# A change to a kernel

A Trainium2 kernel in Tile. Each change is traced through the code before it is run; then its result is given, and at the end why.

## The inputs

From the reference program:

~~~python
D_MODEL = 1024
BATCH = 1
SEQ = 1024
DEPTH = 1
CHUNK = 64
D_MIX = D_MODEL
N_MIXERS = 4
GROUP_W = D_MIX // N_MIXERS
POOL_CH = GROUP_W
POOL_WINDOWS = (2, 4, 8, 16)
POOL_GROUPS = len(POOL_WINDOWS)
POOL_GROUP_CH = POOL_CH // POOL_GROUPS
SGU_CH = GROUP_W
SGU_HEADS = 4
SGU_HEAD_CH = SGU_CH // SGU_HEADS
SGU_BLOCK = 128
SCONV_CH = GROUP_W
SCONV_WIDTH = 3
SSD_INNER = GROUP_W
SSD_HEADDIM = 64
SSD_HEADS = SSD_INNER // SSD_HEADDIM
SSD_GROUPS = 2
SSD_STATE = 128
SSD_CONV = 4
SSD_CHUNK = CHUNK
SSD_BC = SSD_GROUPS * SSD_STATE
SSD_CONV_CH = SSD_INNER + 2 * SSD_BC
IN_COLS = POOL_CH + 2 * SGU_CH + 3 * SCONV_CH + 2 * SSD_INNER + 2 * SSD_BC + SSD_HEADS
D_FF = ((8 * D_MODEL + 3 * 256 - 1) // (3 * 256)) * 256
EPS = 1e-6
kernel_name = 'hybrid_parallel_head_group_streaming_encoder'
_first_inputs = setup_inputs
_narrow_inputs = setup_inputs
~~~

The reference program's inputs, by name, type and shape:

~~~text
x: float32 [1, 1024, 1024]
norm_mix_g: float32 [1, 1024]
w_in: float32 [1, 1024, 2564]
pool_w: float32 [1, 4, 64, 64]
pool_b: float32 [1, 256]
pool_scale: float32 [1, 256]
sgu_ln_g: float32 [1, 256]
sgu_ln_b: float32 [1, 256]
sgu_w: float32 [1, 4, 128, 128]
sgu_b: float32 [1, 4, 128]
sconv_w: float32 [1, 3, 256]
ssd_conv_w: float32 [1, 4, 768]
ssd_conv_b: float32 [1, 768]
ssd_dt_bias: float32 [1, 4]
ssd_a_log: float32 [1, 4]
ssd_d: float32 [1, 4]
ssd_norm_g: float32 [1, 256]
w_out: float32 [1, 1024, 1024]
norm_ffn_g: float32 [1, 1024]
w_gate: float32 [1, 1024, 2816]
w_up: float32 [1, 1024, 2816]
w_down: float32 [1, 2816, 1024]
final_norm_g: float32 [1024]
~~~

## The kernel

This version passes the check below. Parts that the changes do not touch are left out, as marked.

~~~python
from contextlib import ExitStack
import concourse.bass as bass
import concourse.tile as tile
from concourse import mybir
from concourse.masks import make_identity
from concourse._compat import with_exitstack
F32 = mybir.dt.float32
F32R = mybir.dt.float32r
I32 = mybir.dt.int32
AF = mybir.ActivationFunctionType
ALU = mybir.AluOpType
P = 128
S = 1024
D = 1024
NK = D // P
NB = S // P
HS = 512
DFF = 2816
NF = DFF // P
EPS = 1e-6
WK = 1040
NH = 4
C_GMIX, C_GFFN, C_GFIN = 0, 8, 16
C_PB, C_PS = 24, 26
C_SCW = 28
C_CW = 34
C_CB = 58
C_NG = 64
C_SGUB = 66
C_INV = 70
NPAR = C_INV + 32
R_LG, R_LB, R_DTB, R_ALOG, R_D = 0, 256, 512, 516, 520
NROW = 524
@with_exitstack
def encoder_kernel(ctx, tc, xT, w_t, w_z, w_vd, w_u, pool_w, sgu_wT, par, row, w_out, w_gate, w_up, w_down, gfin, out):
    nc = tc.nc
    V = nc.vector
    PSUM = bass.MemoryType.PSUM
    const = ctx.enter_context(tc.tile_pool(name="const", bufs=1))
    hl = ctx.enter_context(tc.tile_pool(name="hl", bufs=1))
    acts = ctx.enter_context(tc.tile_pool(name="acts", bufs=8))
    part = const.tile([P, NPAR], F32, name="part")
    nc.sync.dma_start(out=part, in_=par)
    ident = const.tile([P, P], F32, name="ident")
    make_identity(nc, ident)
    tri = const.tile([P, P], F32, name="tri")
    nc.gpsimd.memset(tri, 1.0)
    nc.gpsimd.affine_select(out=tri, in_=tri, compare_op=ALU.is_ge, fill=0.0, base=0,
                            pattern=[[1, P]], channel_multiplier=-1)
    ones = const.tile([P, P], F32, name="ones")
    nc.gpsimd.memset(ones, 1.0)
    warm = const.tile([P, 1], F32, name="warm")
    nc.scalar.activation(out=warm, in_=ones[:, 0:1], func=AF.Square)
    def pc(c):
        return part[:, c:c + 1]
    def rsqrt(pool, x, n, tag):
        y = pool.tile([P, n], F32, name=f"rs_y_{tag}", tag=f"rs_y{n}", bufs=2)
        t = pool.tile([P, n], F32, name=f"rs_t_{tag}", tag=f"rs_t{n}", bufs=2)
        yi, xi = y.bitcast(I32), x.bitcast(I32)
        V.tensor_scalar(out=yi, in0=xi, scalar1=1, scalar2=None, op0=ALU.arith_shift_right)
        V.tensor_scalar(out=yi, in0=yi, scalar1=-1.0, scalar2=float(0x5F3759DF), op0=ALU.mult, op1=ALU.add)
        for _ in range(3):
            V.tensor_tensor(out=t, in0=y, in1=y, op=ALU.mult)
            V.scalar_tensor_tensor(out=t, in0=t, scalar=-0.5, in1=x, op0=ALU.mult, op1=ALU.mult)
            V.scalar_tensor_tensor(out=y, in0=t, scalar=1.5, in1=y, op0=ALU.add, op1=ALU.mult)
        return y
    def mm3(ps, whi, wlo, xhi, xlo, start, stop, skip=False):
        nc.tensor.matmul(ps, whi, xhi, start=start, stop=False, skip_group_check=skip)
        nc.tensor.matmul(ps, whi, xlo, start=False, stop=False, skip_group_check=skip)
        nc.tensor.matmul(ps, wlo, xhi, start=False, stop=stop, skip_group_check=skip)
    def split(src, hi, lo, scale=None, eng=None):
        if scale is None:
            nc.scalar.copy(out=hi, in_=src)
            (eng or V).tensor_tensor(out=lo, in0=src, in1=hi.bitcast(F32), op=ALU.subtract)
        else:
            nc.scalar.mul(out=hi, in_=src, mul=scale)
            V.scalar_tensor_tensor(out=lo, in0=src, scalar=scale, in1=hi.bitcast(F32),
                                   op0=ALU.mult, op1=ALU.subtract)
    def hl_tiles(k, name):
        hi = hl.tile([P, S], F32R, name=f"{name}_hi{k}", tag=f"hi{k}")
        lo = hl.tile([P, S], F32R, name=f"{name}_lo{k}", tag=f"lo{k}")
        return hi, lo
    def inv_rms(pool, psp, tag, qs, name):
        n = qs[0].shape[1] // P
        ps = psp.tile([P, 512], F32, name=f"ps_ss_{name}", tag=tag)
        for b in range(n):
            for i, q in enumerate(qs):
                nc.tensor.matmul(ps[:, b:b + 1], q[:, b * P:(b + 1) * P], ones[:, 0:1],
                                 start=(i == 0), stop=(i == len(qs) - 1))
        ms = pool.tile([P, n], F32, name=f"ms_{name}", tag=f"ms{n}", bufs=2)
        V.tensor_scalar(out=ms, in0=ps[:, :n], scalar1=1.0 / D, scalar2=EPS, op0=ALU.mult, op1=ALU.add)
        return rsqrt(pool, ms, n, name)
    def rows_by_dma(pool, psp, tag, rn, n, out, name):
        pt = psp.tile([P, 512], F32, name=f"ps_rt_{name}", tag=tag)
        nc.tensor.transpose(pt[0:n, 0:P], rn, ident)
        t = pool.tile([n, P], F32, name=f"rt_{name}", tag=f"rt{n}")
        V.tensor_copy(out=t, in_=pt[0:n, 0:P])
        dr = tc.dram_tile([1, n * P], F32, name=f"rd_{name}")
        nc.sync.dma_start(out=dr.rearrange("o (b s) -> (o b) s", b=n), in_=t)
        nc.sync.dma_start(out=out, in_=dr.to_broadcast([P, n * P]))
    mix = [acts.tile([P, S], F32, name=f"mix{i}", tag="act") for i in range(8)]
    with ExitStack() as a:
        wk = a.enter_context(tc.tile_pool(name="wk", bufs=5))
        whl = a.enter_context(tc.tile_pool(name="whl", bufs=4))
        wraw = a.enter_context(tc.tile_pool(name="wraw", bufs=2))
        bt = a.enter_context(tc.tile_pool(name="bt", bufs=1))
        sb = a.enter_context(tc.tile_pool(name="sb", bufs=1))
        psm = a.enter_context(tc.tile_pool(name="psm", bufs=5, space=PSUM))
        pss = a.enter_context(tc.tile_pool(name="pss", bufs=3, space=PSUM))
        def load_w(src, n, name, cuts=None):
            raw = wraw.tile([P, WK], F32, name=f"wr_{name}", tag="wraw")[:, :n]
            nc.sync.dma_start(out=raw, in_=src)
            hi = whl.tile([P, WK], F32R, name=f"wh_{name}", tag="whi")[:, :n]
            lo = whl.tile([P, WK], F32R, name=f"wl_{name}", tag="wlo")[:, :n]
            for c in cuts or (slice(0, n),):
                split(raw[:, c], hi[:, c], lo[:, c])
            return hi, lo
        def nat_weights(src, n, name):
            return [load_w(src[:, j * 4:(j + 1) * 4, :], 4 * n, f"{name}{j}") for j in range(2)]
        rB = bt.tile([P, S], F32, name="rB")
        vnt = bt.tile([P, NB, 256], F32, name="vnt")
        yzt = bt.tile([P, NB, 256], F32, name="yzt")
        xh, xl = [], []
        qa = [rB, yzt[:, 0:4, :].rearrange("p b c -> p (b c)")]
        first_w = None
        for k in range(NK):
            x = mix[k]
# ... lines 128 to 135 left out
        for k in range(NK):
            x = mix[k]
            q = qa[k % 2] if k < 2 else wk.tile([P, WK], F32, name=f"sq{k}", tag="wk")[:, :S]
# ... lines 139 to 141 left out
        rowt = bt.tile([P, NROW], F32, name="rowt")
        nc.sync.dma_start(out=rowt, in_=row.to_broadcast([P, NROW]))
        wTs = bt.tile([P, NH, P], F32, name="wTs")
        nc.sync.dma_start(out=wTs, in_=sgu_wT)
        nc.gpsimd.memset(wTs[64:128, :, 0:64], 0.0)
        pw = bt.tile([P, 2, P], F32, name="pw")
# ... lines 148 to 151 left out
        def proj_T(i, w_=None):
            hi, lo = w_ or load_w(w_t[i], S, f"t{i}")
            ps = [psm.tile([P, HS], F32, name=f"pt{i}_{h}", tag="mm") for h in range(2)]
            for k in range(NK):
                ks = slice(k * P, (k + 1) * P)
                for w1, x1, first, last in ((hi, xh, True, False), (hi, xl, False, False), (lo, xh, False, True)):
                    for h in range(2):
                        nc.tensor.matmul(ps[h], w1[:, ks], x1[k][:, h * HS:(h + 1) * HS],
                                         start=(k == 0 and first), stop=(k == NK - 1 and last))
            return ps
        def evac(ps, out):
            for h in range(2):
                hs = slice(h * HS, (h + 1) * HS)
                V.tensor_tensor(out=out[:, hs], in0=ps[h], in1=rB[:, hs], op=ALU.mult)
        def causal_conv(pre, taps, c0, out):
            nc.scalar.mul(out=out, in_=pre[:, 0:S], mul=pc(c0))
            for t in range(1, taps):
                V.scalar_tensor_tensor(out=out, in0=pre[:, t:t + S], scalar=pc(c0 + t), in1=out,
                                       op0=ALU.mult, op1=ALU.add)
        def proj_N(ws, n, b, name):
            ps = psm.tile([P, HS], F32, name=f"pn_{name}{b}", tag="mm")
            bs = slice(b * P, (b + 1) * P)
            for k in range(NK):
                hi, lo = (w_[:, (k % 4) * n:(k % 4 + 1) * n] for w_ in ws[k // 4])
                mm3(ps[:, :n], xh[k][:, bs], xl[k][:, bs], hi, lo, k == 0, k == NK - 1)
            return ps
        xbc = []
        def ssd_input(i, ps=None):
            ps = ps or proj_T(i)
            pre = wk.tile([P, WK], F32, name=f"pre{i}", tag="wk")
            nc.gpsimd.memset(pre[:, 0:3], 0.0)
            evac(ps, pre[:, 3:3 + S])
            c = wk.tile([P, WK], F32, name=f"cv{i}", tag="wk")[:, :S]
            causal_conv(pre, 4, C_CW + 4 * i, c)
            o = mix[6 + i] if i < 2 else bt.tile([P, S], F32, name=f"xbc{i}")
            nc.scalar.activation(out=o, in_=c, func=AF.Silu, bias=pc(C_CB + i))
            xbc.append(o)
        dt = sb.tile([P, NB, NH], F32, name="dt")
        vn = [vnt[:, b, :] for b in range(NB)]
        mv = sb.tile([P, NB, 2], F32, name="mv")
        first = proj_T(0, first_w)
        pv = [proj_N(wv, 260, b, "v") for b in range(2)]
        rn = inv_rms(sb, pss, "sm", qa, "x")
        for b in range(NB):
# ... lines 196 to 201 left out
            st = sb.tile([P, 6], F32, name=f"st{b}", tag="st", bufs=2)
# ... lines 203 to 206 left out
        mvr = sb.tile([P, NB], F32, name="mvr")
        V.tensor_scalar(out=mvr, in0=mv[:, :, 1], scalar1=EPS, scalar2=None, op0=ALU.add)
# ... lines 209 to 215 left out
        def small(name):
            return sb.tile([P, NB * NH], F32, name=name)
        dtf = dt.rearrange("p b h -> p (b h)")
        e, z, z2, pl, delta, da = (small(n) for n in ("sp_e", "sp_z", "sp_z2", "sp_p", "delta", "da"))
        V.scalar_tensor_tensor(out=e, in0=dtf, scalar=-1.0, in1=dtf, op0=ALU.mult, op1=ALU.min)
        nc.scalar.activation(out=e, in_=e, func=AF.Exp)
        V.tensor_scalar(out=z, in0=e, scalar1=2.0, scalar2=None, op0=ALU.add)
        V.reciprocal(out=z, in_=z)
        V.tensor_tensor(out=z, in0=z, in1=e, op=ALU.mult)
        V.tensor_tensor(out=z2, in0=z, in1=z, op=ALU.mult)
        V.tensor_scalar(out=pl, in0=z2, scalar1=1.0 / 17, scalar2=None, op0=ALU.mult)
        for m in (15, 13, 11, 9, 7, 5, 3):
            V.scalar_tensor_tensor(out=pl, in0=pl, scalar=1.0 / m, in1=z2, op0=ALU.add, op1=ALU.mult)
        V.scalar_tensor_tensor(out=pl, in0=pl, scalar=1.0, in1=z, op0=ALU.add, op1=ALU.mult)
        V.tensor_scalar(out=e, in0=dtf, scalar1=0.0, scalar2=None, op0=ALU.max)
        V.scalar_tensor_tensor(out=delta, in0=pl, scalar=2.0, in1=e, op0=ALU.mult, op1=ALU.add)
        av = sb.tile([P, NH], F32, name="av")
        nc.scalar.activation(out=av, in_=rowt[:, R_ALOG:R_ALOG + 4], func=AF.Exp)
        V.scalar_tensor_tensor(out=da.rearrange("p (b h) -> p b h", h=NH),
                               in0=delta.rearrange("p (b h) -> p b h", h=NH), scalar=-1.0,
                               in1=av.unsqueeze(1).to_broadcast([P, NB, NH]), op0=ALU.mult, op1=ALU.mult)
        acs, ea, te, dec, dte = (small(n) for n in ("acs", "ea", "te", "dec", "dte"))
        last = sb.tile([P, P], F32, name="last")
        V.tensor_copy(out=last, in_=ident[:, P - 1:P].to_broadcast([P, P]))
        ps = pss.tile([P, 512], F32, name="ps_acs", tag="sm")
        nc.tensor.matmul(ps[:, 0:32], tri, da, start=True, stop=True)
        V.tensor_copy(out=acs, in_=ps[:, 0:32])
        ps2 = pss.tile([P, 512], F32, name="ps_end", tag="sm")
        nc.tensor.matmul(ps2[:, 0:32], last, acs, start=True, stop=True)
        nc.scalar.activation(out=dec, in_=ps2[:, 0:32], func=AF.Exp)
        V.tensor_tensor(out=te, in0=ps2[:, 0:32], in1=acs, op=ALU.subtract)
        nc.scalar.activation(out=te, in_=te, func=AF.Exp)
        nc.scalar.activation(out=ea, in_=acs, func=AF.Exp)
        V.tensor_tensor(out=dte, in0=delta, in1=te, op=ALU.mult)
        ps3 = pss.tile([P, 512], F32, name="ps_acsT", tag="sm")
        nc.tensor.transpose(ps3[0:32, 0:P], acs, ident)
        acsT = sb.tile([32, P], F32, name="acsT")
        V.tensor_copy(out=acsT, in_=ps3[0:32, 0:P])
# ... lines 254 to 263 left out
        ss = sb.tile([P, NB * 2], F32, name="ss")
        yz = [yzt[:, b, :] for b in range(NB)]
        def per_head(t, b):
            return t[:, b * NH:(b + 1) * NH].unsqueeze(2).to_broadcast([P, NH, 64])
        def heads(t):
            return t.rearrange("p (h c) -> p h c", h=NH)
        def ssd_block(b, prev):
            bs = slice(b * P, (b + 1) * P)
            E = sb.tile([P, NH, P], F32, name=f"E{b}", tag="E", bufs=2)
# ... lines 273 to 277 left out
            pt = pss.tile([P, 512], F32, name=f"pt_x{b}", tag="sm")
# ... lines 279 to 281 left out
            xb = sb.tile([P, 512], F32, name=f"xb{b}", tag="xb", bufs=2)
            nc.scalar.copy(out=xb, in_=pt)
            pg = pss.tile([P, 512], F32, name=f"pg{b}", tag="sm")
            for g in range(2):
                nc.tensor.matmul(pg[:, g * P:(g + 1) * P], bT[g][:, bs], cT[g][:, bs], start=True, stop=True)
            Gm = sb.tile([P, 2, P], F32, name=f"Gm{b}", tag="Gm", bufs=1)
# ... lines 288 to 291 left out
            xd = sb.tile([P, 256], F32, name=f"xd{b}", tag="xd", bufs=1)
            xe = sb.tile([P, 256], F32, name=f"xe{b}", tag="xe", bufs=1)
            V.tensor_tensor(out=heads(xd), in0=heads(xb[:, 0:256]), in1=per_head(delta, b), op=ALU.mult)
            V.tensor_tensor(out=heads(xe), in0=heads(xb[:, 0:256]), in1=per_head(dte, b), op=ALU.mult)
            py = pss.tile([P, 512], F32, name=f"py{b}", tag="sm")
# ... lines 297 to 307 left out
            if prev is not None:
                yo = sb.tile([P, 256], F32, name=f"yo{b}", tag="yo", bufs=1)
# ... lines 310 to 312 left out
            for g in range(2):
                jk = sb.tile([P, P], F32, name=f"jk{b}{g}", tag="jk", bufs=1)
                nc.scalar.activation(out=jk, in_=y[:, g * P:(g + 1) * P], func=AF.Square,
                                     accum_out=ss[:, 2 * b + g:2 * b + g + 1])
            if b < NB - 1:
                pst = pss.tile([P, 512], F32, name=f"pst{b}", tag="sm")
# ... lines 319 to 321 left out
                new = sb.tile([P, 256], F32, name=f"prev{b}", tag="prev", bufs=2)
# ... lines 323 to 329 left out
        def ssd_end():
            V.tensor_scalar(out=ss, in0=ss, scalar1=1.0 / P, scalar2=EPS, op0=ALU.mult, op1=ALU.add)
            rs = rsqrt(sb, ss, NB * 2, "y")
            for b0 in range(0, NB, 2):
                pt = pss.tile([P, 512], F32, name=f"pty{b0}", tag="sm")
# ... lines 335 to 344 left out
        def gating(wu, b0):
            pt = pss.tile([P, 512], F32, name=f"ptb{b0}", tag="sm")
            for b in (b0, b0 + 1):
                pm = pss.tile([P, 512], F32, name=f"pm{b}", tag="sm")
# ... lines 349 to 351 left out
                mb = sb.tile([P, 256], F32, name=f"mb{b}", tag="mb", bufs=2)
# ... lines 353 to 362 left out
        def pooling(t):
            ps = proj_T(6 + t)
            xp = wk.tile([P, WK], F32, name=f"pp{t}", tag="wk")
# ... lines 366 to 368 left out
            for n, w in enumerate((2, 4) if t == 0 else (2, 4, 8, 16)):
                nxt = wk.tile([P, WK], F32, name=f"ps{t}_{w}", tag="wk")
# ... lines 371 to 384 left out
            for h in range(2):
                pq = pss.tile([P, 512], F32, name=f"pq{t}{h}", tag="sm")
# ... lines 387 to 390 left out
        def conv_c(t):
            gate_c[t] = wk.tile([P, WK], F32, name=f"cc{t}", tag="wk")[:, :S]
            evac(proj_T(8 + 3 * t), gate_c[t])
        def conv_h(t):
            cc = gate_c[t]
            ch = wk.tile([P, WK], F32, name=f"ch{t}", tag="wk")
            nc.gpsimd.memset(ch[:, 0:2], 0.0)
            evac(proj_T(9 + 3 * t), ch[:, 2:2 + S])
            V.tensor_tensor(out=ch[:, 2:2 + S], in0=ch[:, 2:2 + S], in1=cc, op=ALU.mult)
            causal_conv(ch, 3, C_SCW + 3 * t, cc)
            nc.gpsimd.tensor_tensor(out=cc, in0=cc, in1=rB, op=ALU.mult)
        def conv_b(t):
            ps = proj_T(10 + 3 * t)
            for h in range(2):
                hs = slice(h * HS, (h + 1) * HS)
                V.tensor_tensor(out=mix[4 + t][:, hs], in0=ps[h], in1=gate_c[t][:, hs], op=ALU.mult)
        wu = nat_weights(w_u, 256, "u")
        fill = [lambda: (gating(wu, 0), gating(wu, 2)), lambda: (gating(wu, 4), gating(wu, 6)),
                lambda: pooling(0), lambda: pooling(1), lambda: conv_c(0), lambda: conv_h(0),
                lambda: conv_c(1), lambda: conv_h(1)]
# ... lines 411 to 417 left out
    ext = ctx.enter_context(tc.tile_pool(name="ext", bufs=1, reuse_waits="tile"))
    sml = ctx.enter_context(tc.tile_pool(name="sml", bufs=1, reuse_waits="tile"))
    fp = ctx.enter_context(tc.tile_pool(name="fp", bufs=8, space=PSUM, reuse_waits="tile"))
    def bank(name):
        return fp.tile([P, HS], F32, name=name, tag="b")
# ... lines 423 to 427 left out
    T = {}
    def t_tiles(i, j, name):
        if i < 3:
            pool = ext2 if i == 2 else ext
            hi = pool.tile([P, S], F32R, name=f"{name}h{j}", tag=f"eh{i}{j}")
            lo = pool.tile([P, S], F32R, name=f"{name}l{j}", tag=f"el{i}{j}")
            return hi, lo
        return hl_tiles((i - 3) * 2 + j, name)
    def t_set(i, name):
        ts = [t_tiles(i, j, name) for j in range(2)]
        return [tuple(t[:, (kt % 2) * HS:(kt % 2 + 1) * HS] for t in ts[kt // 2]) for kt in range(4)]
    def squares(pool, d, s0, n, qa):
        src = h1[d][:, s0:s0 + n]
        if d < 2:
            nc.scalar.activation(out=qa[d], in_=src, func=AF.Square)
        else:
            q = pool.tile([P, HS], F32, name=f"q_{s0}_{n}_{d}", tag="q", bufs=2)[:, :n]
            nc.scalar.activation(out=q, in_=src, func=AF.Square)
            (V if d % 2 else nc.gpsimd).tensor_tensor(out=qa[d % 2], in0=qa[d % 2], in1=q, op=ALU.add)
    def sums(pool, n, name, tag=None, bufs=1):
        return [pool.tile([P, HS], F32, name=f"qa_{name}{i}", tag=tag or f"qa{i}", bufs=bufs)[:, :n] for i in range(2)]
    h1, rB2 = [], []
    def normed(pool, k, th, name, tag, bufs):
        t = pool.tile([P, HS], F32, name=name, tag=tag, bufs=bufs)
        V.scalar_tensor_tensor(out=t, in0=h1[k][:, th * HS:(th + 1) * HS], scalar=pc(C_GFFN + k), in1=rB2[th],
                               op0=ALU.mult, op1=ALU.mult)
        return t
    def rms_rows(rn2, th):
        r_ = sml.tile([P, HS], F32, name=f"rB2_{th}")
        rows_by_dma(sml, fp, "b", rn2, 4, r_, f"h{th}")
        rB2.append(r_)
    with tc.tile_pool(name="ro", bufs=1, side="right", reuse_waits="tile") as ro:
        wo, qa = [], []
        for th in range(2):
            qa.append(sums(sml, HS, f"h{th}"))
            hs = slice(th * HS, (th + 1) * HS)
            for d in range(NK):
                if th == 0:
                    raw = ro.tile([P, S], F32, name=f"or{d}", tag="raw", bufs=2)
                    nc.sync.dma_start(out=raw, in_=w_out[d])
                    hi = ro.tile([P, S], F32R, name=f"oh{d}")
                    lo = ro.tile([P, S], F32R, name=f"ol{d}")
                    split(raw, hi, lo)
                    wo.append((hi, lo))
                    t = acts.tile([P, S], F32, name=f"h{d}", tag="act")
# ... lines 473 to 482 left out
                if th == 1 and d == 2:
                    rms_rows(rn2, 0)
                    T[1], T[2] = t_set(0, "t1"), t_set(1, "t2")
                    for i in (1, 2):
                        for j in range(4):
                            split(normed(sml, 4 * (i - 1) + j, 0, f"n{i}{j}", "q", 2), *T[i][j])
    NP = NF // 2
    ext2 = ctx.enter_context(tc.tile_pool(name="ext2", bufs=1, reuse_waits="tile"))
    rf = ctx.enter_context(tc.tile_pool(name="rf", bufs=1, reuse_waits="tile"))
    def raw_tile(src, name):
        t = rf.tile([P, HS], F32, name=name, tag="raw", bufs=8)
        if src is not None:
            nc.sync.dma_start(out=t, in_=src)
        return t
    def w_pair(src, name, eng=None, tag="w", bufs=5):
        hi = rf.tile([P, HS], F32R, name=f"{name}h", tag=f"{tag}h", bufs=bufs)
        lo = rf.tile([P, HS], F32R, name=f"{name}l", tag=f"{tag}l", bufs=bufs)
        split(src, hi, lo, eng=eng)
        return hi, lo
    def sg_tile(name):
        return rf.tile([P, HS], F32, name=name, tag="sg", bufs=5)
    def blocks(w, c):
        return [w[2 * c + i][:, j * HS:(j + 1) * HS] for i in range(2) for j in range(2)]
    def minus(eng, out, a_, b_):
        eng.tensor_tensor(out=out, in0=a_, in1=b_, op=ALU.subtract)
    def strassen(w, c, name, done):
        a11, a12, a21, a22 = (raw_tile(s, f"r{name}{c}_{i}") for i, s in enumerate(blocks(w, c)))
        A, B, C, E = (bank(f"p{name}{c}{n}") for n in "ABCE")
        G = nc.gpsimd
        def product(i, src, ps, first, eng=None):
            hi, lo = w_pair(src, f"w{name}{c}_{i}", eng)
            for kt in range(4):
                ks = slice(kt * P, (kt + 1) * P)
                mm3(ps, hi[:, ks], lo[:, ks], *T[i][kt], first and kt == 0, kt == 3, not first)
        product(1, a11, A, True)
        c11 = sg_tile(f"{name}{c}11")
        nc.scalar.copy(out=c11, in_=A)
        product(2, a12, B, True)
        V.tensor_tensor(out=c11, in0=c11, in1=B, op=ALU.add)
        done(0, c11)
        s1, s2 = raw_tile(None, f"s1{name}{c}"), raw_tile(None, f"s2{name}{c}")
        G.tensor_tensor(out=s1, in0=a21, in1=a22, op=ALU.add)
        minus(G, s2, s1, a11)
        minus(G, a21, a11, a21)
        minus(G, a12, a12, s2)
        product(4, a22, C, True)
        product(6, s2, A, False)
        c12 = sg_tile(f"{name}{c}12")
        nc.scalar.copy(out=c12, in_=A)
        product(5, s1, E, True)
        product(7, a21, A, False)
        u3 = sml.tile([P, HS], F32, name=f"u3{name}{c}", tag="q", bufs=2)
        nc.scalar.copy(out=u3, in_=A)
        c22, c21 = sg_tile(f"{name}{c}22"), sg_tile(f"{name}{c}21")
        V.tensor_tensor(out=c22, in0=u3, in1=E, op=ALU.add)
        done(3, c22)
        V.tensor_tensor(out=c21, in0=u3, in1=C, op=ALU.add)
        done(2, c21)
        product(3, a12, E, False)
        V.tensor_tensor(out=c12, in0=c12, in1=E, op=ALU.add)
        done(1, c12)
    def g_split(g):
        return [w_pair(t, f"g{t.name}", tag=f"g{i}", bufs=1) for i, t in enumerate(g)]
    def load_down(c):
        wd = {}
        for dh in range(2):
            for i in range(2):
                f = 2 * c + i
                wd[i, dh] = w_pair(raw_tile(w_down[f * P:(f + 1) * P, dh * HS:(dh + 1) * HS], f"rd{f}{dh}"), f"wd{f}{dh}")
        return wd
    def down(c, gs, wd, d, s0, n):
        ps = bank(f"pd{c}_{s0}_{d}")[:, :n]
        ds_ = slice((d % 4) * P, (d % 4 + 1) * P)
        o = s0 % HS
        for i in range(2):
            hi, lo = gs[2 * i + s0 // HS]
            wh, wl = wd[i, d // 4]
            mm3(ps, wh[:, ds_], wl[:, ds_], hi[:, o:o + n], lo[:, o:o + n], i == 0, i == 1)
        V.tensor_tensor(out=h1[d][:, s0:s0 + n], in0=ps, in1=h1[d][:, s0:s0 + n], op=ALU.add)
    w0 = {}
    for n, (w, i) in enumerate(((w_gate, 0), (w_up, 0), (w_gate, 1), (w_up, 1))):
        for j in range(2):
            m = 2 * n + j
            src = raw_tile(w[i][:, j * HS:(j + 1) * HS], f"r0{m}")
            w0[n, j] = w_pair(src, f"w0{m}", **({} if m < 5 else dict(tag=f"g{m - 5}", bufs=1)))
    g = [None] * 4
    def plain(n, th, ks):
        i, up = n // 2, n % 2
        ps = bank(f"p0{th}{n}")
        for q, k in enumerate(ks):
            hi, lo = w0[n, k // 4]
            cs = slice((k % 4) * P, (k % 4 + 1) * P)
            mm3(ps, hi[:, cs], lo[:, cs], *b_of[th][k // 4][k % 4], q == 0, q == 7)
        if not up:
            g[2 * i + th] = sg_tile(f"g0{i}{th}")
            nc.scalar.activation(out=g[2 * i + th], in_=ps, func=AF.Silu)
        else:
            t = g[2 * i + th]
            V.tensor_tensor(out=t, in0=t, in1=ps, op=ALU.mult)
    b_of = [[T[1], T[2]], None]
    plain(0, 0, range(8))
    rn2 = inv_rms(sml, fp, "b", qa[1], "h1")
# ... lines 585 to 588 left out
    T[3], T[5], T[6], T[4] = t_set(2, "t3"), t_set(3, "t5"), t_set(4, "t6"), t_set(5, "t4")
    b12s = t_set(6, "b12")
    t3f = []
    n12, n22 = [], []
    for j in range(4):
        n12.append(normed(rf, j, 1, f"n12{j}", "raw", 8))
        split(n12[j], *b12s[j])
        n22.append(normed(rf, 4 + j, 1, f"n22{j}", "raw", 8))
        split(n22[j], *T[3][j])
    for j in range(4):
        if j < 2:
            t = rf.tile([P, HS], F32, name=f"t7f{j}", tag=f"g3{'hl'[j]}")
        else:
            t = sml.tile([P, HS], F32, name=f"t7f{j}", tag=f"qa{j - 2}")
        minus(nc.gpsimd, t, n22[j], n12[j])
        t3f.append(t)
        n11 = normed(sml, j, 0, f"n11{j}", "q", 2)
        minus(nc.gpsimd, n11, n12[j], n11)
        split(n11, *T[5][j])
        minus(nc.gpsimd, n12[j], n22[j], n11)
        split(n12[j], *T[6][j])
        n21 = normed(sml, 4 + j, 0, f"n21{j}", "q", 2)
        minus(nc.gpsimd, n21, n21, n12[j])
        split(n21, *T[4][j])
    b_of[1] = [b12s, T[3]]
    for n in range(4):
        plain(n, 1, [0, 4, 1, 5, 2, 6, 3, 7])
    T[7] = t_set(6, "t7")
    for j in range(4):
        split(t3f[j], *T[7][j])
    gs = g_split(g)
    for c in range(1, NP):
        g = [None] * 4
        def gate_done(i, t):
            nc.scalar.activation(out=t, in_=t, func=AF.Silu)
            g[i] = t
        def up_done(i, t):
            nc.gpsimd.tensor_tensor(out=g[i], in0=g[i], in1=t, op=ALU.mult)
        strassen(w_gate, c, "g", gate_done)
        wd = load_down(c - 1)
        for dh in range(2):
            for th in range(2):
                for d in range(4):
                    down(c - 1, gs, wd, dh * 4 + d, th * HS, HS)
        strassen(w_up, c, "u", up_done)
        gs = g_split(g)
    c = NP - 1
    hn = []
    for b in range(NB):
        t = ext.tile([P, S], F32, name=f"hn{b}", tag=f"e{'hl'[b % 2]}{b // 4}{b // 2 % 2}")
# ... lines 639 to 644 left out
    gf = hl.tile([P, S], F32, name="gf", tag="hi4")
    nc.sync.dma_start(out=gf, in_=gfin.to_broadcast([P, S]))
    wd = load_down(c)
    ss = sml.tile([P, 2, NB], F32, name="ssf")
    ms = sml.tile([P, NB], F32, name="msf")
    def block(b):
        bs = slice(b % 4 * P, (b % 4 + 1) * P)
        for q in range(2):
            qs = slice(q * HS, (q + 1) * HS)
            ps = bank(f"pn{b}{q}")
            for i in range(2):
                hi, lo = gs[2 * i + b // 4]
                mm3(ps, hi[:, bs], lo[:, bs], *wd[i, q], i == 0, i == 1)
            V.tensor_tensor(out=hn[b][:, qs], in0=ps, in1=hn[b][:, qs], op=ALU.add)
            jk = sml.tile([P, HS], F32, name=f"jk{b}{q}", tag="q", bufs=2)
            nc.scalar.activation(out=jk, in_=hn[b][:, qs], func=AF.Square, accum_out=ss[:, q, b:b + 1])
    def norm(b0, n):
        bs = slice(b0, b0 + n)
        m = ms[:, bs]
        V.tensor_tensor(out=m, in0=ss[:, 0, bs], in1=ss[:, 1, bs], op=ALU.add)
        V.tensor_scalar(out=m, in0=m, scalar1=1.0 / D, scalar2=EPS, op0=ALU.mult, op1=ALU.add)
        r = rsqrt(sml, m, n, f"f{b0}")
        for b in range(b0, b0 + n):
            for q in range(2):
                t = hn[b][:, q * HS:(q + 1) * HS]
                (V if b == NB - 1 and q else nc.gpsimd).tensor_tensor(out=t, in0=t, in1=gf[:, q * HS:(q + 1) * HS],
                                                                      op=ALU.mult)
        for b in range(b0, b0 + n):
            if b == NB - 1:
                for q in range(2):
                    t = hn[b][:, q * HS:(q + 1) * HS]
                    if q:
                        V.tensor_scalar(out=t, in0=t, scalar1=r[:, b - b0:b - b0 + 1], scalar2=None, op0=ALU.mult)
                    else:
                        nc.scalar.mul(out=t, in_=t, mul=r[:, b - b0:b - b0 + 1])
                    nc.sync.dma_start(out=out[b * P:(b + 1) * P, q * HS:(q + 1) * HS], in_=t)
            else:
                nc.scalar.mul(out=hn[b], in_=hn[b], mul=r[:, b - b0:b - b0 + 1])
                nc.sync.dma_start(out=out[b * P:(b + 1) * P, :], in_=hn[b])
# ... lines 684 to 689 left out
def _layout(i):
# ... lines 691 to 693 left out
    def tiles(m, width):
        k, n = m.shape
        return f(m.reshape(k // P, P, n // width, width).transpose(2, 1, 0, 3))
    def cols(v, n):
        return f(v).reshape(n, P).T
# ... lines 699 to 701 left out
    w_t = np.concatenate([w[:, c_x], w[:, c_bc], w[:, c_pool], *conv], axis=1)
# ... lines 703 to 708 left out
    par = np.concatenate([
        cols(i["norm_mix_g"], 8), cols(i["norm_ffn_g"], 8), cols(i["final_norm_g"], 8),
        cols(i["pool_b"], 2), cols(i["pool_scale"], 2), sc, cw, cols(i["ssd_conv_b"], 6),
        cols(i["ssd_norm_g"], 2), f(i["sgu_b"])[0].T, inv[0], inv[1]], axis=1)
    row = np.concatenate([f(i[n]).reshape(1, -1) for n in
                          ("sgu_ln_g", "sgu_ln_b", "ssd_dt_bias", "ssd_a_log", "ssd_d")], axis=1)
    return {
        "xT": f(f(i["x"])[0].T),
        "w_t": tiles(w_t, P).reshape(14, P, S),
        "w_z": nat(w[:, c_z]),
# ... lines 719 to 724 left out
        "w_out": tiles(f(i["w_out"])[0], P).reshape(NK, P, S),
        "w_gate": tiles(f(i["w_gate"])[0], P).reshape(NF, P, S),
        "w_up": tiles(f(i["w_up"])[0], P).reshape(NF, P, S),
        "w_down": f(i["w_down"])[0],
        "gfin": f(i["final_norm_g"]).reshape(1, D),
    }
def kernel(**inputs):
    import numpy as np
    import concourse.bacc as bacc
    from concourse.bass_utils import run_bass_kernel_spmd
    nc = bacc.Bacc("TRN2", target_bir_lowering=False, num_devices=1, dynamic_dma_scratch_size=256)
    arrays, args = {}, []
    for name, a in _layout(inputs).items():
        arrays[f"in_{name}"] = a
        args.append(nc.dram_tensor(f"in_{name}", a.shape, mybir.dt.from_np(a.dtype), kind="ExternalInput").ap())
    args.append(nc.dram_tensor("out", (S, D), F32, kind="ExternalOutput").ap())
    with tile.TileContext(nc) as tc:
        encoder_kernel(tc, *args)
    r = run_bass_kernel_spmd(nc, [arrays], core_ids=[0])
    return r.results[0]["out"][None]
~~~

## The check

Each version is built for the chip and then run in the instruction-level simulator with its race detector on. The run must end, and the outputs must be finite and agree with the reference within bounds. A version can fail by a data race, a semaphore race, a deadlock, NaN or inf, wrong values, a read of memory that it has not written, or a refusal by the build. The simulator fills memory that was never written with NaN and refuses most reads of bytes that still belong to an earlier tile. Tile gives a tile its slot at its first write; tiles of one tag take their slots in the order in which the code first writes them, while other ready work may be reordered; a deadlock over slots is found when the kernel is built.

## Change 1, to the kernel above

~~~diff
--- before.py
+++ after.py
@@ -17,6 +17,7 @@
 HS = 512
 DFF = 2816
 NF = DFF // P
+NP = NF // 2 - 1
 EPS = 1e-6
 WK = 1040
 NH = 4
@@ -32,7 +33,7 @@
 R_LG, R_LB, R_DTB, R_ALOG, R_D = 0, 256, 512, 516, 520
 NROW = 524
 @with_exitstack
-def encoder_kernel(ctx, tc, xT, w_t, w_z, w_vd, w_u, pool_w, sgu_wT, par, row, w_out, w_gate, w_up, w_down, gfin, out):
+def encoder_kernel(ctx, tc, xT, w_t, w_z, w_vd, w_u, pool_w, sgu_wT, par, row, w_out, w_gate, w_up, w_dp, w_dl, gfin, out):
     nc = tc.nc
     V = nc.vector
     PSUM = bass.MemoryType.PSUM
@@ -43,14 +44,10 @@
     nc.sync.dma_start(out=part, in_=par)
     ident = const.tile([P, P], F32, name="ident")
     make_identity(nc, ident)
-    tri = const.tile([P, P], F32, name="tri")
-    nc.gpsimd.memset(tri, 1.0)
-    nc.gpsimd.affine_select(out=tri, in_=tri, compare_op=ALU.is_ge, fill=0.0, base=0,
-                            pattern=[[1, P]], channel_multiplier=-1)
-    ones = const.tile([P, P], F32, name="ones")
+    ones = const.tile([P, 1], F32, name="ones")
     nc.gpsimd.memset(ones, 1.0)
     warm = const.tile([P, 1], F32, name="warm")
-    nc.scalar.activation(out=warm, in_=ones[:, 0:1], func=AF.Square)
+    nc.scalar.activation(out=warm, in_=ones, func=AF.Square)
     def pc(c):
         return part[:, c:c + 1]
     def rsqrt(pool, x, n, tag):
@@ -85,15 +82,15 @@
         ps = psp.tile([P, 512], F32, name=f"ps_ss_{name}", tag=tag)
         for b in range(n):
             for i, q in enumerate(qs):
-                nc.tensor.matmul(ps[:, b:b + 1], q[:, b * P:(b + 1) * P], ones[:, 0:1],
+                nc.tensor.matmul(ps[:, b:b + 1], q[:, b * P:(b + 1) * P], ones,
                                  start=(i == 0), stop=(i == len(qs) - 1))
         ms = pool.tile([P, n], F32, name=f"ms_{name}", tag=f"ms{n}", bufs=2)
         V.tensor_scalar(out=ms, in0=ps[:, :n], scalar1=1.0 / D, scalar2=EPS, op0=ALU.mult, op1=ALU.add)
         return rsqrt(pool, ms, n, name)
-    def rows_by_dma(pool, psp, tag, rn, n, out, name):
+    def rows_by_dma(pool, psp, tag, rn, n, out, name, rt=None, bufs=1):
         pt = psp.tile([P, 512], F32, name=f"ps_rt_{name}", tag=tag)
         nc.tensor.transpose(pt[0:n, 0:P], rn, ident)
-        t = pool.tile([n, P], F32, name=f"rt_{name}", tag=f"rt{n}")
+        t = pool.tile([n, P], F32, name=f"rt_{name}", tag=rt or f"rt{n}", bufs=bufs)
         V.tensor_copy(out=t, in_=pt[0:n, 0:P])
         dr = tc.dram_tile([1, n * P], F32, name=f"rd_{name}")
         nc.sync.dma_start(out=dr.rearrange("o (b s) -> (o b) s", b=n), in_=t)
@@ -120,6 +117,10 @@
         rB = bt.tile([P, S], F32, name="rB")
         vnt = bt.tile([P, NB, 256], F32, name="vnt")
         yzt = bt.tile([P, NB, 256], F32, name="yzt")
+        tri = bt.tile([P, P], F32, name="tri")
+        nc.gpsimd.memset(tri, 1.0)
+        nc.gpsimd.affine_select(out=tri, in_=tri, compare_op=ALU.is_ge, fill=0.0, base=0,
+                                pattern=[[1, P]], channel_multiplier=-1)
         xh, xl = [], []
         qa = [rB, yzt[:, 0:4, :].rearrange("p b c -> p (b c)")]
         first_w = None
@@ -417,6 +418,7 @@
         conv_b(1)
     ext = ctx.enter_context(tc.tile_pool(name="ext", bufs=1, reuse_waits="tile"))
     sml = ctx.enter_context(tc.tile_pool(name="sml", bufs=1, reuse_waits="tile"))
+    NM = 7
     fp = ctx.enter_context(tc.tile_pool(name="fp", bufs=8, space=PSUM, reuse_waits="tile"))
     def bank(name):
         return fp.tile([P, HS], F32, name=name, tag="b")
@@ -441,11 +443,11 @@
         if d < 2:
             nc.scalar.activation(out=qa[d], in_=src, func=AF.Square)
         else:
-            q = pool.tile([P, HS], F32, name=f"q_{s0}_{n}_{d}", tag="q", bufs=2)[:, :n]
+            q = pool.tile([P, HS], F32, name=f"q_{s0}_{n}_{d}", tag="m", bufs=NM)[:, :n]
             nc.scalar.activation(out=q, in_=src, func=AF.Square)
             (V if d % 2 else nc.gpsimd).tensor_tensor(out=qa[d % 2], in0=qa[d % 2], in1=q, op=ALU.add)
-    def sums(pool, n, name, tag=None, bufs=1):
-        return [pool.tile([P, HS], F32, name=f"qa_{name}{i}", tag=tag or f"qa{i}", bufs=bufs)[:, :n] for i in range(2)]
+    def sums(name):
+        return [sml.tile([P, HS], F32, name=f"qa_{name}{i}", tag="m", bufs=NM) for i in range(2)]
     h1, rB2 = [], []
     def normed(pool, k, th, name, tag, bufs):
         t = pool.tile([P, HS], F32, name=name, tag=tag, bufs=bufs)
@@ -453,13 +455,13 @@
                                op0=ALU.mult, op1=ALU.mult)
         return t
     def rms_rows(rn2, th):
-        r_ = sml.tile([P, HS], F32, name=f"rB2_{th}")
-        rows_by_dma(sml, fp, "b", rn2, 4, r_, f"h{th}")
+        r_ = sml.tile([P, HS], F32, name=f"rB2_{th}", tag="m", bufs=NM)
+        rows_by_dma(sml, fp, "b", rn2, 4, r_, f"h{th}", "m", NM)
         rB2.append(r_)
     with tc.tile_pool(name="ro", bufs=1, side="right", reuse_waits="tile") as ro:
         wo, qa = [], []
         for th in range(2):
-            qa.append(sums(sml, HS, f"h{th}"))
+            qa.append(sums(f"h{th}"))
             hs = slice(th * HS, (th + 1) * HS)
             for d in range(NK):
                 if th == 0:
@@ -485,86 +487,133 @@
                     T[1], T[2] = t_set(0, "t1"), t_set(1, "t2")
                     for i in (1, 2):
                         for j in range(4):
-                            split(normed(sml, 4 * (i - 1) + j, 0, f"n{i}{j}", "q", 2), *T[i][j])
-    NP = NF // 2
+                            split(normed(sml, 4 * (i - 1) + j, 0, f"n{i}{j}", "m", NM), *T[i][j])
+    NR, NW = 5, 3
     ext2 = ctx.enter_context(tc.tile_pool(name="ext2", bufs=1, reuse_waits="tile"))
     rf = ctx.enter_context(tc.tile_pool(name="rf", bufs=1, reuse_waits="tile"))
     def raw_tile(src, name):
-        t = rf.tile([P, HS], F32, name=name, tag="raw", bufs=8)
+        t = rf.tile([P, HS], F32, name=name, tag="raw", bufs=NR)
         if src is not None:
             nc.sync.dma_start(out=t, in_=src)
         return t
-    def w_pair(src, name, eng=None, tag="w", bufs=5):
+    def w_pair(src, name, eng=None, tag="w", bufs=NW):
         hi = rf.tile([P, HS], F32R, name=f"{name}h", tag=f"{tag}h", bufs=bufs)
         lo = rf.tile([P, HS], F32R, name=f"{name}l", tag=f"{tag}l", bufs=bufs)
         split(src, hi, lo, eng=eng)
         return hi, lo
     def sg_tile(name):
-        return rf.tile([P, HS], F32, name=name, tag="sg", bufs=5)
+        return sml.tile([P, HS], F32, name=name, tag="m", bufs=NM)
     def blocks(w, c):
         return [w[2 * c + i][:, j * HS:(j + 1) * HS] for i in range(2) for j in range(2)]
     def minus(eng, out, a_, b_):
         eng.tensor_tensor(out=out, in0=a_, in1=b_, op=ALU.subtract)
-    def strassen(w, c, name, done):
+    def strassen(w, c, name, done, between):
         a11, a12, a21, a22 = (raw_tile(s, f"r{name}{c}_{i}") for i, s in enumerate(blocks(w, c)))
-        A, B, C, E = (bank(f"p{name}{c}{n}") for n in "ABCE")
+        A, B, E = (bank(f"p{name}{c}{n}") for n in "ABE")
         G = nc.gpsimd
-        def product(i, src, ps, first, eng=None):
-            hi, lo = w_pair(src, f"w{name}{c}_{i}", eng)
+        last, steps = {}, [iter(())]
+        def product(i, src, ps):
+            hi, lo = w_pair(src, f"w{name}{c}_{i}")
+            first = id(ps) not in last
+            last[id(ps)] = i
             for kt in range(4):
                 ks = slice(kt * P, (kt + 1) * P)
                 mm3(ps, hi[:, ks], lo[:, ks], *T[i][kt], first and kt == 0, kt == 3, not first)
-        product(1, a11, A, True)
-        c11 = sg_tile(f"{name}{c}11")
-        nc.scalar.copy(out=c11, in_=A)
-        product(2, a12, B, True)
-        V.tensor_tensor(out=c11, in0=c11, in1=B, op=ALU.add)
+                if kt % 2:
+                    next(steps[0], None)
+        def part(n):
+            t = sg_tile(f"{name}{c}{n}")
+            nc.scalar.copy(out=t, in_=A)
+            return t
+        def plus(t, ps):
+            V.tensor_tensor(out=t, in0=t, in1=ps, op=ALU.add)
+        product(1, a11, A)
+        c11 = part(11)
+        product(2, a12, B)
+        plus(c11, B)
         done(0, c11)
         s1, s2 = raw_tile(None, f"s1{name}{c}"), raw_tile(None, f"s2{name}{c}")
         G.tensor_tensor(out=s1, in0=a21, in1=a22, op=ALU.add)
         minus(G, s2, s1, a11)
         minus(G, a21, a11, a21)
         minus(G, a12, a12, s2)
-        product(4, a22, C, True)
-        product(6, s2, A, False)
-        c12 = sg_tile(f"{name}{c}12")
-        nc.scalar.copy(out=c12, in_=A)
-        product(5, s1, E, True)
-        product(7, a21, A, False)
-        u3 = sml.tile([P, HS], F32, name=f"u3{name}{c}", tag="q", bufs=2)
-        nc.scalar.copy(out=u3, in_=A)
-        c22, c21 = sg_tile(f"{name}{c}22"), sg_tile(f"{name}{c}21")
-        V.tensor_tensor(out=c22, in0=u3, in1=E, op=ALU.add)
+        product(6, s2, A)
+        c12 = part(12)
+        steps[0] = between(0)
+        next(steps[0])
+        product(5, s1, E)
+        product(7, a21, A)
+        c22 = part(22)
+        plus(c22, E)
         done(3, c22)
-        V.tensor_tensor(out=c21, in0=u3, in1=C, op=ALU.add)
-        done(2, c21)
-        product(3, a12, E, False)
-        V.tensor_tensor(out=c12, in0=c12, in1=E, op=ALU.add)
+        steps[0] = between(1)
+        next(steps[0])
+        product(4, a22, A)
+        done(2, A)
+        product(3, a12, E)
+        plus(c12, E)
         done(1, c12)
-    def g_split(g):
-        return [w_pair(t, f"g{t.name}", tag=f"g{i}", bufs=1) for i, t in enumerate(g)]
-    def load_down(c):
-        wd = {}
-        for dh in range(2):
-            for i in range(2):
-                f = 2 * c + i
-                wd[i, dh] = w_pair(raw_tile(w_down[f * P:(f + 1) * P, dh * HS:(dh + 1) * HS], f"rd{f}{dh}"), f"wd{f}{dh}")
-        return wd
-    def down(c, gs, wd, d, s0, n):
-        ps = bank(f"pd{c}_{s0}_{d}")[:, :n]
-        ds_ = slice((d % 4) * P, (d % 4 + 1) * P)
-        o = s0 % HS
-        for i in range(2):
-            hi, lo = gs[2 * i + s0 // HS]
-            wh, wl = wd[i, d // 4]
-            mm3(ps, wh[:, ds_], wl[:, ds_], hi[:, o:o + n], lo[:, o:o + n], i == 0, i == 1)
-        V.tensor_tensor(out=h1[d][:, s0:s0 + n], in0=ps, in1=h1[d][:, s0:s0 + n], op=ALU.add)
+    def g_split(g, c):
+        g11, g12, g21, g22 = g
+        X = {}
+        def put(i, src):
+            X[i] = w_pair(src, f"x{c}_{i}", tag=f"g{i - 1}", bufs=1)
+        put(1, g11)
+        put(2, g21)
+        t1, t2 = sg_tile(f"xt1{c}"), sg_tile(f"xt2{c}")
+        minus(V, t1, g12, g11)
+        minus(V, t2, g22, t1)
+        put(6, t2)
+        put(5, t1)
+        minus(V, g12, g22, g12)
+        put(7, g12)
+        minus(V, g21, g21, t2)
+        put(4, g21)
+        put(3, g22)
+        return X
+    AT = {1: 0, 2: 1, 4: 2, 7: 3, 5: 4, 6: 5, 3: 6}
+    def down(c, X, dp):
+        R = rf.tile([P, 7, P], F32, name=f"rd{c}{dp}", tag="rd")
+        nc.sync.dma_start(out=R[:, 0:4, :], in_=w_dp[c, dp])
+        G = nc.gpsimd
+        a = [R[:, i, :] for i in range(7)]
+        G.tensor_tensor(out=a[4], in0=a[3], in1=a[2], op=ALU.add)
+        minus(G, a[5], a[4], a[0])
+        minus(G, a[3], a[0], a[3])
+        minus(G, a[6], a[1], a[5])
+        hi = rf.tile([P, 7, P], F32R, name=f"dh{c}{dp}", tag="dh")
+        lo = rf.tile([P, 7, P], F32R, name=f"dl{c}{dp}", tag="dl")
+        split(R, hi, lo)
+        A, B, E = (bank(f"pd{c}{dp}{n}") for n in "ABE")
+        def product(i, ps, first):
+            mm3(ps, hi[:, AT[i], :], lo[:, AT[i], :], *X[i], first, True, not first)
+        def add(d, th, ps):
+            t = h1[d][:, th * HS:(th + 1) * HS]
+            V.tensor_tensor(out=t, in0=ps, in1=t, op=ALU.add)
+        product(1, A, True)
+        add(dp, 0, A)
+        product(2, B, True)
+        add(dp, 0, B)
+        product(5, E, True)
+        yield
+        product(6, A, False)
+        add(dp, 1, A)
+        yield
+        product(7, A, False)
+        add(dp + 4, 1, A)
+        add(dp + 4, 1, E)
+        yield
+        product(4, A, False)
+        add(dp + 4, 0, A)
+        yield
+        product(3, E, False)
+        add(dp, 1, E)
     w0 = {}
     for n, (w, i) in enumerate(((w_gate, 0), (w_up, 0), (w_gate, 1), (w_up, 1))):
         for j in range(2):
             m = 2 * n + j
             src = raw_tile(w[i][:, j * HS:(j + 1) * HS], f"r0{m}")
-            w0[n, j] = w_pair(src, f"w0{m}", **({} if m < 5 else dict(tag=f"g{m - 5}", bufs=1)))
+            w0[n, j] = w_pair(src, f"w0{m}", **({} if m < NW else dict(tag=f"g{m - NW}", bufs=1)))
     g = [None] * 4
     def plain(n, th, ks):
         i, up = n // 2, n % 2
@@ -591,23 +640,20 @@
     t3f = []
     n12, n22 = [], []
     for j in range(4):
-        n12.append(normed(rf, j, 1, f"n12{j}", "raw", 8))
+        n12.append(normed(rf, j, 1, f"n12{j}", "raw", NR))
         split(n12[j], *b12s[j])
-        n22.append(normed(rf, 4 + j, 1, f"n22{j}", "raw", 8))
+        n22.append(normed(rf, 4 + j, 1, f"n22{j}", "raw", NR))
         split(n22[j], *T[3][j])
     for j in range(4):
-        if j < 2:
-            t = rf.tile([P, HS], F32, name=f"t7f{j}", tag=f"g3{'hl'[j]}")
-        else:
-            t = sml.tile([P, HS], F32, name=f"t7f{j}", tag=f"qa{j - 2}")
+        t = rf.tile([P, HS], F32, name=f"t7f{j}", tag=f"g{5 + j // 2}{'hl'[j % 2]}")
         minus(nc.gpsimd, t, n22[j], n12[j])
         t3f.append(t)
-        n11 = normed(sml, j, 0, f"n11{j}", "q", 2)
+        n11 = normed(sml, j, 0, f"n11{j}", "m", NM)
         minus(nc.gpsimd, n11, n12[j], n11)
         split(n11, *T[5][j])
         minus(nc.gpsimd, n12[j], n22[j], n11)
         split(n12[j], *T[6][j])
-        n21 = normed(sml, 4 + j, 0, f"n21{j}", "q", 2)
+        n21 = normed(sml, 4 + j, 0, f"n21{j}", "m", NM)
         minus(nc.gpsimd, n21, n21, n12[j])
         split(n21, *T[4][j])
     b_of[1] = [b12s, T[3]]
@@ -616,23 +662,24 @@
     T[7] = t_set(6, "t7")
     for j in range(4):
         split(t3f[j], *T[7][j])
-    gs = g_split(g)
-    for c in range(1, NP):
+    X = g_split(g, 0)
+    for c in range(1, NP + 1):
         g = [None] * 4
         def gate_done(i, t):
-            nc.scalar.activation(out=t, in_=t, func=AF.Silu)
-            g[i] = t
+            if i == 2:
+                g[i] = sg_tile(f"g{c}21")
+                nc.scalar.activation(out=g[i], in_=t, func=AF.Silu)
+            else:
+                nc.scalar.activation(out=t, in_=t, func=AF.Silu)
+                g[i] = t
         def up_done(i, t):
-            nc.gpsimd.tensor_tensor(out=g[i], in0=g[i], in1=t, op=ALU.mult)
-        strassen(w_gate, c, "g", gate_done)
-        wd = load_down(c - 1)
-        for dh in range(2):
-            for th in range(2):
-                for d in range(4):
-                    down(c - 1, gs, wd, dh * 4 + d, th * HS, HS)
-        strassen(w_up, c, "u", up_done)
-        gs = g_split(g)
-    c = NP - 1
+            (V if i in (1, 2) else nc.gpsimd).tensor_tensor(out=g[i], in0=g[i], in1=t, op=ALU.mult)
+        strassen(w_gate, c, "g", gate_done, lambda i: down(c - 1, X, i))
+        strassen(w_up, c, "u", up_done, lambda i: down(c - 1, X, 2 + i))
+        if c < NP:
+            X = g_split(g, c)
+        else:
+            gs = [w_pair(t, f"x{c}_{i}", tag=f"g{i}", bufs=1) for i, t in enumerate(g)]
     hn = []
     for b in range(NB):
         t = ext.tile([P, S], F32, name=f"hn{b}", tag=f"e{'hl'[b % 2]}{b // 4}{b // 2 % 2}")
@@ -644,7 +691,10 @@
         hn.append(t)
     gf = hl.tile([P, S], F32, name="gf", tag="hi4")
     nc.sync.dma_start(out=gf, in_=gfin.to_broadcast([P, S]))
-    wd = load_down(c)
+    wd = {}
+    for q in range(2):
+        for i in range(2):
+            wd[i, q] = w_pair(raw_tile(w_dl[i, :, q * HS:(q + 1) * HS], f"rl{i}{q}"), f"wl{i}{q}", tag=f"g{4 + 2 * i + q}" if i + q < 2 else "w", bufs=1 if i + q < 2 else NW)
     ss = sml.tile([P, 2, NB], F32, name="ssf")
     ms = sml.tile([P, NB], F32, name="msf")
     def block(b):
@@ -656,7 +706,7 @@
                 hi, lo = gs[2 * i + b // 4]
                 mm3(ps, hi[:, bs], lo[:, bs], *wd[i, q], i == 0, i == 1)
             V.tensor_tensor(out=hn[b][:, qs], in0=ps, in1=hn[b][:, qs], op=ALU.add)
-            jk = sml.tile([P, HS], F32, name=f"jk{b}{q}", tag="q", bufs=2)
+            jk = sml.tile([P, HS], F32, name=f"jk{b}{q}", tag="m", bufs=NM)
             nc.scalar.activation(out=jk, in_=hn[b][:, qs], func=AF.Square, accum_out=ss[:, q, b:b + 1])
     def norm(b0, n):
         bs = slice(b0, b0 + n)
@@ -712,6 +762,7 @@
         cols(i["ssd_norm_g"], 2), f(i["sgu_b"])[0].T, inv[0], inv[1]], axis=1)
     row = np.concatenate([f(i[n]).reshape(1, -1) for n in
                           ("sgu_ln_g", "sgu_ln_b", "ssd_dt_bias", "ssd_a_log", "ssd_d")], axis=1)
+    w_d = f(i["w_down"])[0].reshape(NF, P, D)
     return {
         "xT": f(f(i["x"])[0].T),
         "w_t": tiles(w_t, P).reshape(14, P, S),
@@ -725,7 +776,8 @@
         "w_out": tiles(f(i["w_out"])[0], P).reshape(NK, P, S),
         "w_gate": tiles(f(i["w_gate"])[0], P).reshape(NF, P, S),
         "w_up": tiles(f(i["w_up"])[0], P).reshape(NF, P, S),
-        "w_down": f(i["w_down"])[0],
+        "w_dp": f(w_d[:NF - 2].reshape(NP, 2, P, 2, 4, P).transpose(0, 4, 2, 3, 1, 5)[:, :, :, [0, 0, 1, 1], [0, 1, 1, 0]]),
+        "w_dl": w_d[NF - 2:],
         "gfin": f(i["final_norm_g"]).reshape(1, D),
     }
 def kernel(**inputs):
~~~

### Trace

1. Hunks in order.
- Module `NP = NF // 2 - 1` = 10. The argument `w_down` becomes `w_dp, w_dl`.
- `tri` moves from `const` to `bt`, and `ones` shrinks to [P,1].
- `rows_by_dma` takes a tag and bufs for its `rt` tile.
- Tag "m" in `sml` with 7 slots holds the old `q`, `qa`, `rB2`, `rt4` and `sg` tiles.
- `NR, NW = 5, 3`: tag "raw" goes 8 to 5, and "wh"/"wl" go 5 to 3.
- `strassen` uses three banks, a new product order and interleaved `between` generators.
- `g_split` makes seven pairs (tags g0..g6), and `down` is a seven-product scheme with `rd`, `dh`, `dl`.
- `w0` puts m ≥ 3 in g0..g4, and `t7f` goes to g5, g6.
- The main loop, the `wd` of the tail and the host layouts change.

2. Host layout. `w_d[:20].reshape(10,2,P,2,4,P).transpose(0,4,2,3,1,5)` has axes (c, dp, partition, d-half, f, m). The adjacent index lists give (0,0),(0,1),(1,1),(1,0), that is a11, a12, a22, a21, with shape [10,4,128,4,128]. `w_dp[c, dp]` is [128,4,128] and fits `R[:, 0:4, :]`. The dict order w_gate, w_up, w_dp, w_dl, gfin matches the signature. Other parts of `_layout` are left out.

3. Algebra of `down`. a[4]=a21+a22=s1; a[5]=s1−a11=s2; a[3]=a11−a21=s3; a[6]=a12−s2=s4. `AT` sends 5→4, 6→5, 7→3, 3→6, 4→2, which matches. `g_split` gives t1=g12−g11, t2=g22−t1, X7=g22−g12, X4=g21−t2, X3=g22. Adds to h1:
- (dp,0) receives P1+P2;
- (dp,1) receives P1+P6, then P5+P3;
- (dp+4,1) receives P1+P6+P7, then P5;
- (dp+4,0) receives P1+P6+P7+P4.
Each is the right block of the Winograd form.

4. Generator trips. The first `next` runs products 1, 2, 5. `product(5)` at kt=1 and kt=3 runs 6 and 7; `product(7)` at kt=1 and kt=3 runs 4 and 3. The end is absorbed by `next(steps[0], None)`. The second generator is drained the same way by products 4 and 3. dp is 0, 1 in gate and 2, 3 in up, for c−1 = 0, a middle 4 and the last 9. Nothing is skipped.

5. PSUM in `strassen`. A takes P1, P6, P7, P4; only P1 starts a group. E takes P5, then P3. The reads fall between these writes, and the later matmuls must add: the bits were set by P1 or P5, and the Trainium skill's PSUM page says a matmul without `first_mm` adds where the bit is set and that VectorE/ScalarE accesses do not alter the bits. The interleaved `down` matmuls use other banks, since two live tiles never share one. Three and three banks are six of eight.

6. Is `done(2, A)` legal? Gate: ScalarE reads PSUM into a new `g{c}21`. Up: `(V if i in (1, 2) else nc.gpsimd)` sends i=2 to VectorE with one PSUM input. GpSimd sees only SBUF tiles, for i=0 and 3. Legal.

7. Tag "m", seven slots. In the `ro` loop qa_h1 (2) and rB2_0 stay, leaving four for transients. During the T-building stage, rB2_0, rB2_1, g[0], g[2] stay, leaving three. In up: four gate tiles, c11 (released by `done(0)`), c12, c22, at most six afterwards. `g_split`: four plus t1, t2. All fit.

8. Tag "raw" in the n12/n22 loop. In code order n12_0, n22_0, n12_1, n22_1, n12_2 take all five slots, and n22_2 has none. Do all five stay held? The second loop's j=0 work reads n12[0] and n22[0] only, writes g5h and tag "m", and depends on nothing blocked. It can be moved ahead as ready work, after which n12_0 and n22_0 are released. j=1 then frees two more. So eight tiles over five slots alone do not prove a cycle here; the outcome depends on reordering, which is allowed.

9. Tag "raw" in `strassen(w_gate, 1, ...)`. The first writes are the DMAs of a11, a12, a21, a22 (four slots) and s1 by `G.tensor_tensor(out=s1, in0=a21, in1=a22...)` (fifth). Then `minus(G, s2, s1, a11)` first writes s2, a sixth tile, with `NR` = 5. Can any of the five be released before it?
- s1 and a11 are inputs of that very instruction.
- a12 is read by `minus(G, a12, a12, s2)`, which needs s2.
- a21 is rewritten by `minus(G, a21, a11, a21)` and then read by `product(7, a21, A)`.
- a22 is read by `product(4, a22, A)`, whose split has no data need for s2.

10. Can the splits of a22 or a21 move ahead, as in step 8? `product` calls `w_pair`, whose tiles have tags "wh"/"wl". Their first writes keep code order: w_1, w_2, w_6, w_5, w_7, w_4, w_3. So w_7 and w_4 are first written only after w_6. w_6 is `split(s2, ...)`, which reads s2. So a21 and a22 both wait on w_6, w_6 waits on s2, and s2 waits on a "raw" slot held by a11, a12, a21, a22 or s1. The cycle closes, and no permitted reordering opens it. Earlier "raw" tiles cannot help, as five slots are the whole pool and six tiles must coexist. With eight slots six fitted.

11. Space, by tag. `rf` before: raw 16, w 20, g 16, sg 10 = 62 KiB. After: raw 10, w 12, g 28, rd/dh/dl 10.5 = 60.5 KiB. `sml` goes from about 12.5 to 14 KiB; `const` loses about 1 KiB and `bt` gains 0.5. No net growth in the late phase, so a space refusal is not suggested.

12. Tail. wd uses g4, g6, g5 and "w"; gs uses g0..g3. The last readers of X are the matmuls of `down(9)`, drained inside the up `strassen`. No fault appears.

13. Weighing. The algebra, generators, PSUM groups and tag "m" hold. Step 8 is only a possible jam; step 10 is certain on every schedule: six simultaneously needed "raw" tiles in five slots, with the only escape shut by the order of tag "w". Slot deadlocks are found while the kernel is built, before any value is computed. The forecast is a deadlock on s2 in the first `strassen`, or at the n12/n22 tiles just before it.

Verdict before the run: it deadlocks (chance of passing: 4 in 100).

### Result

The version deadlocked.

~~~text
DeadlockException: Deadlock detected!
Tile gf_8453 (needed by I-8454, InstDMACopy from kernel.py::693) is waiting for a slot of tag 'hi4' of pool 'hl' (bufs=1); all of that tag's slots are held by t4_hi4_3285.
Tile s2g1_3585 (needed by I-3587, InstTensorTensor from kernel.py::509) is waiting for a slot of tag 'raw' of pool 'rf' (bufs=5); all of that tag's slots are held by rg1_0_3537, rg1_1_3539, rg1_2_3541, rg1_3_3543, s1g1_3584.
Tile rd03_3910 (needed by I-3911, InstDMACopy from kernel.py::577) is waiting for a slot of tag 'rd' of pool 'rf' (bufs=1); all of that tag's slots are held by rd02_3833.
Tile dh02_3839 (needed by I-3841, InstTensorCopy from kernel.py::70) is waiting for a slot of tag 'dh' of pool 'rf' (bufs=1); all of that tag's slots are held by dh01_3691.
If the tiles on a line above must be live at the same time, raise bufs= for their tag or give some of them another tag.
  line 793, in kernel: with tile.TileContext(nc) as tc:
~~~

## Trying a fix

Steps 9 and 10 found this: s2g1_3585 is the sixth "raw" tile over five slots, held by rg1_0 to rg1_3 and s1g1. A repair can remove the sixth tile; a11 has no reader after s2 and s3, so s2 can overwrite it.

~~~diff
--- before.py
+++ after.py
@@ -533,10 +533,10 @@
         plus(c11, B)
         done(0, c11)
-        s1, s2 = raw_tile(None, f"s1{name}{c}"), raw_tile(None, f"s2{name}{c}")
+        s1 = raw_tile(None, f"s1{name}{c}")
         G.tensor_tensor(out=s1, in0=a21, in1=a22, op=ALU.add)
-        minus(G, s2, s1, a11)
         minus(G, a21, a11, a21)
-        minus(G, a12, a12, s2)
-        product(6, s2, A)
+        minus(G, a11, s1, a11)
+        minus(G, a12, a12, a11)
+        product(6, a11, A)
         c12 = part(12)
         steps[0] = between(0)
~~~

Each strassen call now needs exactly five raw tiles, and all have their last reads before the next call's first writes in code order. The in-place subtraction follows both reads of a11, by the split of product 1 and by s3, and adds no space. The gf, rd03 and dh02 waits lie behind the blocked products. The remaining risk is a hidden fault in code the first build never scheduled, mainly the tail. Chance of passing: 86 in 100.

The patched version passed the check.

The run confirms that five `raw` tiles per `strassen` call are enough; the patched version was not run on a chip. The patch cures the fault and keeps `NR` at 5. It adds an ordering: s2 now waits for product 1's split of a11 and for s3. No slot is spare, and the n12/n22 loop still sends eight tiles through five slots, relying on reordering, so it is the other place to watch.

## Why change 1 failed

The deciding rule is the stated one that tiles of one tag are first written in code order. It reaches across tags here: a11 is read by the blocked subtraction itself, and each of the other four `raw` tiles can be freed only by a split that itself writes `wh` and `wl` tiles, and those stand behind the split of s2. Before the change, `bufs=8` held all six tiles at once, so none had to be freed early.

On a chip nothing differs, since the build yields no program.

On a chip. The build stops while the instructions are being ordered, so no program exists and nothing reaches a chip.

The trace in hindsight. The forecast was right, and steps 9 and 10 decided it. Its alternative, a jam at the n12/n22 tiles left open by step 8, did not occur: the message lists no such tile, and the patched version passed with `NR` still 5. Step 7 counts the `ro` loop partly across left-out lines; no `m` tile is on the list. The waits on `hi4`, `rd` and `dh` were not forecast; the patch left their tags alone and they went with the first fault, so they were consequences.

To carry over. When a change lowers `bufs` of a shared tag, count the tiles live at the tightest instruction, its new output included. If they exceed the slots, look for one holder that can be freed first. None can when each holder's last reader is the blocked instruction, needs its output, or must itself write a tile of another tag that stands, in the code order of that tag's first writes, behind a tile whose first write needs the blocked instruction's output.
